# A change to a kernel

A Trainium2 kernel in raw Bass. Each change is traced through the code before it is run; then its result is given, and at the end why.

## The inputs

From the reference program:

~~~python
D_MODEL = 1024
BATCH = 1
SEQ = 512
DEPTH = 1
CHUNK = 64
Q_BLOCK = 128
NORM_EPS = 1e-6
MASK_VALUE = -1e30
TINY = 1e-30
MIX_WIDTH = D_MODEL
HGRN_HEADS = 4
HGRN_WIDTH = MIX_WIDTH // 4
HGRN_KEY_DIM = HGRN_WIDTH // HGRN_HEADS
HGRN_VAL_DIM = HGRN_WIDTH // HGRN_HEADS
POOL_WINDOWS = (2, 4, 8, 16)
POOL_GROUPS = len(POOL_WINDOWS)
POOL_WIDTH = MIX_WIDTH // 4
POOL_GROUP_DIM = POOL_WIDTH // POOL_GROUPS
FOX_HEADS = 8
FOX_WIDTH = MIX_WIDTH // 2
FOX_HEAD_DIM = FOX_WIDTH // FOX_HEADS
IN_WIDTHS = (HGRN_WIDTH, HGRN_WIDTH, HGRN_WIDTH, HGRN_WIDTH,
             POOL_WIDTH, POOL_WIDTH,
             FOX_WIDTH, FOX_WIDTH, FOX_WIDTH, FOX_WIDTH, FOX_HEADS)
IN_WIDTH = int(sum(IN_WIDTHS))
IN_SPLIT_POINTS = tuple(int(v) for v in np.cumsum(IN_WIDTHS)[:-1])
RWKV_HEAD = 64
RWKV_HEADS = D_MODEL // RWKV_HEAD
RWKV_DIM = RWKV_HEADS * RWKV_HEAD
DECAY_LORA = 64
ICLR_LORA = 64
GATE_LORA = 160
GN_EPS = 64e-5
RWKV_COLS = sum(RWKV_SPLIT)
NSA_HEAD = 64
CONV_W = 3
def setup_inputs(seed=0):
    out = dict(first_inputs(seed))
    for name, value in second_inputs(seed + 1).items():
        if name != "x":
            out[name + "_2"] = value
    return out
def setup_inputs(seed=0):
    import zlib
    import numpy as np
    out = dict(_drawn_inputs(seed))
    spreads = {}
    factors = {'rwkv_a0_2': 2.791, 'rwkv_ln_b_2': 4.801, 'cmp_pos_k_2': 8.0, 'ffn_conv_b_2': 4.124}
    for name, (base, spread) in spreads.items():
        noise = np.random.default_rng([zlib.crc32(name.encode()), seed]).standard_normal(out[name].shape)
        drawn = base * np.exp(spread * noise) if base else spread * noise
        out[name] = __import__('jax').numpy.asarray(drawn.astype(out[name].dtype))
    for name, factor in factors.items():
        out[name] = (out[name] * factor).astype(out[name].dtype)
    return out
~~~

## The kernel

This version passes the check below. Parts that the changes do not touch are left out, as marked.

~~~python
import concourse.bass as bass
from concourse import mybir
from contextlib import ExitStack
FP32 = mybir.dt.float32
FP32R = mybir.dt.float32r
ALU = mybir.AluOpType
ACT = mybir.ActivationFunctionType
AX = mybir.AxisListType
P = 128
T = 512
TT = T // P
D = 1024
KT = D // P
DH = 64
EPS = 1e-6
TINY = 1e-30
BIG_NEG, BIG_POS, FAR = -1e30, 1e30, 1e32
BANKS, FEW_BANKS = 8, 6
# ... lines 19 to 22 left out
D_FF = 2816
# ... lines 24 to 38 left out
PIECE = 1024
# ... lines 40 to 52 left out
P1 = ("fc0", "f0", "f1", "q0", "q1", "ga0", "ga1", "gb0", "gb1", "i", "gc0", "gc1", "gc2", "gc3",
# ... lines 54 to 56 left out
def build_program(nc, d, x_saved, out):
    with ExitStack() as ctx:
        sems = {}
        def sem(name):
            if name not in sems:
                sems[name] = ctx.enter_context(nc.semaphore(name))
            return sems[name]
# ... lines 64 to 67 left out
        stat = tensor("stat", 256)
# ... lines 69 to 77 left out
        def view(at, *dims, of=arena):
            n = words(dims)
            v = of[:, at:at + n]
            if len(dims) == 2:
                v = v.rearrange("p (a b) -> p a b", a=dims[0])
            elif len(dims) == 3:
                v = v.rearrange("p (a b c) -> p a b c", a=dims[0], b=dims[1])
            elif len(dims) == 4:
                v = v.rearrange("p (a b c e) -> p a b c e", a=dims[0], b=dims[1], c=dims[2])
            return v
# ... lines 88 to 105 left out
        ident, head_ones = cst("ident"), cst("head_ones")
        head_sel = head_ones[:, 0:P:DH]
        dist, causal = cst("dist"), cst("mask")
        x_tok = view(0, TT, D)
# ... lines 110 to 117 left out
        y_tok1 = view(at, TT, D)
        gain1 = view(at + 4096, D)
# ... lines 120 to 141 left out
        norm_1 = view(at, TT, D)
# ... lines 143 to 149 left out
        norm_2 = view(S0 + 16384, TT, D)
# ... lines 151 to 228 left out
        y_tok2 = view(at + 13312, TT, D)
        gain2 = view(at + 17408, D)
        act_t = named("act_t", S0 + FF_TILES * T, FF_TILES, T, dtype=FP32)
        act_hi, act_lo = named("act_hi", S0, FF_TILES, T), named("act_lo", S0 + FF_TILES * T, FF_TILES, T)
        norm_3 = view(S0, TT, D)
# ... lines 234 to 237 left out
        gain3 = view(at + 2056 + 3072, D)
        y_tok3 = view(8192, TT, D)
        base = {}
# ... lines 241 to 298 left out
        def job(*key):
# ... lines 300 to 380 left out
        def ra(q, kind, n=0):
# ... lines 382 to 389 left out
        def ps(j):
            return bank[bank_use(j)[0]][:, :]
        def wait_full(eng, j):
            b, n = bank_use(j)
            eng.wait_ge(full[b], n + 1)
        def wait_read(eng, j):
            b, n = bank_use(j)
            eng.wait_ge(free[b], n + 1)
        def claim(pe, j):
            b, n = bank_use(j)
            if n:
                pe.wait_ge(free[b], n)
            elif b >= FEW_BANKS:
                pe.wait_ge(sem("hg_taken"), b - FEW_BANKS + 1)
# ... lines 404 to 410 left out
        def add_use(loads, k, width, cuts, releases):
# ... lines 412 to 415 left out
            for (ks, cs), (how, value) in zip(cuts, releases):
                p = len(pieces)
                nk, nc_ = ks.stop - ks.start, cs.stop - cs.start
                hi = view((p % 2) * PIECE, nk, nc_, of=hi_ring)
                pieces.append((n, raw[:, ks, cs], raw_r[:, ks, cs], hi))
                released.append((how, value))
                if how == "job":
                    piece_of[value] = p
        def channels(job, *loads, apart=1):
# ... lines 425 to 441 stand in the diff
                        ends.append(("read", token_reads[0]))
                add_use([(0, src)], nk, width, cuts, ends)
                k += nk
            for i in range(TT - 1):
                piece_of[job + i] = piece_of[job + TT - 1]
# ... lines 447 to 453 left out
        tokens(base["p1", "i"], w1, 512, 256)
        for name, at_, pairs in (("gc", 3072, 2), ("u", 1024, 1), ("qc", 1536, 2), ("kc", 2048, 2)):
            for n in range(pairs):
# ... lines 457 to 463 stand in the diff
            for m, kind in ((1, "k"), (0, "r"), (2, "v")):
                channels(ra(q, kind), (0, cols(w2, 1024 * m + 256 * q, 1024 * m + 256 * q + 256)),
                         apart=ra(q, kind, 1) - ra(q, kind))
# ... lines 467 to 481 left out
        for hf in range(2):
            for m, (w, a) in enumerate(((w2, zg), (w2, zg + D), (d["w_branch_rwkv_2"], 0), (d["w_branch_nsa_2"], 0))):
                for n in range(2):
# ... lines 485 to 497 stand in the diff
        w_loaded = [sem(f"w_loaded{n}") for n in range(RAW_SLOTS)]
        w_hi, w_lo, w_read = sem("w_hi"), sem("w_lo"), sem("w_read")
        def wait_released(eng, p):
            how, value = released[p]
            if how == "job":
# ... lines 503 to 516 stand in the diff
            for dst, src in pairs:
                act.dma_start(dst, src).then_inc(sem("loaded_" + name), 16)
# ... lines 519 to 521 left out
        def have(eng, name, times=1):
            eng.wait_ge(sem("loaded_" + name), load_total[name] * times)
# ... lines 524 to 526 left out
        L_HG = plan_loads("hg", [(hg_masks, d["c_levels"]), (hg_reset, d["c_rwkv"][:, 1088:1600])])
# ... lines 528 to 569 left out
        ATT = {"fox": (0, FOX_HEADS * TT // 4, fox_quad, (fox_prob, fox_more), fox_pt),
# ... lines 571 to 577 left out
            return stat[:, 178 + 4 * (k % 3):182 + 4 * (k % 3)]
# ... lines 579 to 588 stand in the diff
                    wait_released(sp, [p for p in range(len(pieces)) if pieces[p][0] == n - RAW_SLOTS][-1])
# ... lines 590 to 601 stand in the diff
                ins.then_inc(full[bank_use(j)[0]], 1)
            def transposes(j, tiles, width=P):
                claim(pe, j)
                for i, t in enumerate(tiles):
                    ins = pe.transpose(ps(j)[:, i * P:(i + 1) * P], t, ident)
                fill(j, ins)
# ... lines 608 to 612 left out
            def take_piece():
                _, _, lo, hi = pieces[taken[0]]
# ... lines 615 to 632 stand in the diff
                        if k0 == 0:
# ... lines 634 to 650 stand in the diff
                def scores(s, b):
                    w = (s % TT + 1) * P
                    at_ = b * w if shared(s) else 0
                    last = b == 1 or not shared(s)
# ... lines 655 to 669 left out
                def turn(k, n):
                    units = turn_units(k, n)
                    pe.wait_ge(sem("probs_ready"), 4 * (done + k) + units[-1] + 1)
                    transposes(order["T", k, n], [unit(probs, 4 * k + m)[:, x * P:(x + 1) * P]
                                                  for m in units for x in range(k % TT + 1)])
                for s in range(quads + 3):
# ... lines 676 to 684 left out
                    if s >= 3:
# ... lines 686 to 697 left out
                        pe.wait_ge(sem("factors_ready"), done + k + 1)
                        for b in range(2):
                            for x in range(2):
                                ins = mm(ps(j)[x * DH:x * DH + DH, 256 + b * P:256 + (b + 1) * P],
                                         across(factors(k)[:, 2 * b + x:2 * b + x + 1]), ident)
                        fill(j, ins)
                    if s < len(between):
# ... lines 705 to 715 stand in the diff
                    pe.wait_ge(sem("forget_ready"), 2)
# ... lines 717 to 731 left out
            for name in P1:
# ... lines 733 to 736 left out
                        transposes(base["hk"] + n, [hg_k[:, n, c * P:(c + 1) * P] for c in range(TT)])
# ... lines 738 to 744 stand in the diff
                    c = STATE_AFTER[name]
# ... lines 746 to 748 left out
                    for i in range(TT):
                        wait_read(pe, base["p1", "i"] + i)
# ... lines 751 to 793 left out
            for name in P1:
                if name[0:2] in ("qc", "kc"):
                    wait_read(pe, base["p1", name])
            for i in range(TT):
                wait_read(pe, base["p1", "v"] + i)
# ... lines 799 to 809 stand in the diff
            heads = [(n, x, 2 * n + x, both[x]) for n in range(2) for x in range(2)]
            def pair_of_tiles(j, g, w, x):
                claim(pe, j)
# ... lines 813 to 818 left out
            def turned(j, g, w):
# ... lines 820 to 1131 left out
            for hf in range(2):
                for m, x in enumerate((h_both, h_both, (oa_hi, oa_lo), (ob_hi, ob_lo))):
                    if hf == 0 and m >= 2:
                        pe.wait_ge(sem("oa_lo" if m == 2 else "ob_lo"), KT)
# ... lines 1136 to 1151 stand in the diff
                ins.then_inc(act_step, 1)
                steps[0] += 1
                return steps[0]
            def run(o, i, f, **kw):
                return act.activation(o, i, f, **kw)
            def read(j, ins):
                ins.then_inc(free[bank_use(j)[0]], 1)
            def copy_out(j, o, scale=1.0, width=512, parts=slice(0, P)):
                wait_full(act, j)
                read(j, run(o, ps(j)[parts, 0:width], ACT.Copy, scale=scale))
            next_piece = [0]
            def stream_to(j, ahead=1):
                while next_piece[0] < min(piece_of[j] + 1 + ahead, len(pieces)):
                    p = next_piece[0]
                    next_piece[0] += 1
                    n, raw, _, hi = pieces[p]
                    act.wait_ge(w_loaded[n % RAW_SLOTS], loaded_at[n])
                    if p >= 2:
                        wait_released(act, p - 2)
                    run(hi, raw, ACT.Copy).then_inc(w_hi, 1)
            def hi_of(name, o, i):
                run(o, i, ACT.Copy).then_inc(sem(name + "_hi"), 1)
            def norm_hi(n, gain):
                for k in range(KT):
# ... lines 1176 to 1192 stand in the diff
            def attend(name, between=()):
                order = base[name]
                done, quads, _, probs, pt = ATT[name]
                def exponential(k, n):
                    wait_read(act, order["S", k, n])
                    prob = unit(probs, 4 * k + n)[:, 0:(k % TT + 1) * P]
                    run(prob, prob, ACT.Exp, scale=-1.0, bias=least(4 * k + n),
                        accum_out=sums(k)[:, n:n + 1]).then_inc(sem("probs_ready"), 1)
                def copy_turned(k, n):
                    units, w = turn_units(k, n), (k % TT + 1) * P
                    first, m = (4 * k + units[0]) % 8, len(units)
# ... lines 1204 to 1206 left out
                for s in range(quads + 2):
# ... lines 1208 to 1217 left out
                                copy_turned(s - 2, n)
# ... lines 1219 to 1229 stand in the diff
                    wait_full(act, base["hl", i - 2] + 3)
# ... lines 1231 to 1233 left out
            for name in P1:
                j = base["p1", name]
                stream_to(j)
                kind, n = name.rstrip("0123456789"), int(name[-1]) if name[-1].isdigit() else 0
                if name in SILU:
                    s = SILU_NO[name]
                    if s >= 2:
                        wait_read(act, base["p1", SILU_NAME[s - 2]])
# ... lines 1242 to 1265 left out
                if name == "q1":
# ... lines 1267 to 1271 left out
                    run(fc_e[0:8, :], fc_e[0:8, :], ACT.Ln, bias=1.0).then_inc(sem("fox_log"), 1)
                    run(hg_log, hg_log, ACT.Ln, bias=1.0).then_inc(sem("hg_logs"), 1)
# ... lines 1274 to 1284 left out
            for c in range(2):
                act.wait_ge(sem("hg_summed"), c + 1)
                run(hg_o[:, c, :], bank[6 + c][:, :], ACT.Copy).then_inc(sem("hg_taken"), 1)
            for c in range(2):
                act.wait_ge(sem("hg_taken"), c + 1)
                run(hg_sq[:, c, :], hg_o[:, c, :], ACT.Square).then_inc(sem("hg_squares"), 1)
            def hg_root():
                wait_read(act, base["fox"]["squares", 0])
                run(hg_stat, hg_stat, ACT.Sqrt).then_inc(sem("hg_root"), 1)
# ... lines 1294 to 1300 left out
            phase_loads(act, "y1", L_Y1)
            phase_loads(act, "x1", L_X1)
# ... lines 1303 to 1322 stand in the diff
                mixes[0] += 1
# ... lines 1324 to 1345 left out
            def y_out(q):
                o = y_q.rearrange("p c (n x v) -> p c n x v", n=2, x=2)
                for x in range(2):
                    j = J[q, "y", x]
                    wait_full(act, j)
                    read(j, run(o[:, :, :, x, :], ps(j).rearrange("p (c n v) -> p c n v", c=TT, n=2), ACT.Copy))
# ... lines 1352 to 1357 stand in the diff
                for kind, dst, bias in (("decay", lw_q, "w0"), ("a", av_q, "a0")):
                    for n in range(2):
                        j = J[q, kind, n]
# ... lines 1361 to 1363 left out
                run(t1_q[:, 0, :], k_q[:, 0, :], ACT.Square, scale=params("k_k", 2 * q)).then_inc(sem("kk_squares"), 1)
# ... lines 1365 to 1367 left out
                run(t1_q[:, 1, :], k_q[:, 1, :], ACT.Square, scale=params("k_k", 2 * q + 1)).then_inc(sem("kk_squares"), 1)
# ... lines 1369 to 1372 left out
                run(pm_q, b_q, ACT.Exp, bias=stat[:, 32:33], scale=LOG_DECAY).then_inc(sem("decays_ready"), 1)
# ... lines 1374 to 1378 left out
                run(kk_stat, kk_stat, ACT.Sqrt).then_inc(sem("kk_root"), 1)
# ... lines 1380 to 1500 left out
            for hf in range(2):
# ... lines 1502 to 1504 left out
                for m, dst in enumerate((sig_a, sig_b)):
                    for c in range(4):
# ... lines 1507 to 1510 left out
                        for k in (2 * c, 2 * c + 1) if hf == 0 else ():
                            if m == 0:
                                hi_of("ob", ob_hi[:, k, :], nsa_o[:, k, :])
                            else:
                                act.wait_ge(sem("ob_lo"), KT)
                                hi_of("oa", oa_hi[:, k, :], oa_t[:, k, :])
                for c in range(8):
# ... lines 1518 to 1520 left out
                        hi_of("m", m_hi[:, 4 * hf + c - 4, :], m_t[:, 4 * hf + c - 4, :])
# ... lines 1522 to 1532 stand in the diff
                for m in range(4):
                    u = 4 * n + m
                    stream_to(base["ff"] + u)
# ... lines 1536 to 1548 left out
                        hi_of("act", act_hi[:, m, :], act_t[:, m, :])
# ... lines 1550 to 1574 stand in the diff
                wait_read(pool, base["p1", f"u{c}"])
                after(pool.tensor_copy(pool_pad[:, c, 16:528], u_b[:, c, :]))
            have(pool, "start")
            for c in range(2):
# ... lines 1579 to 1584 left out
                else:
                    after(pool.tensor_tensor(a[:, 16:528], b[:, 16:528], b[:, 14:526], ALU.add))
                    after(pool.tensor_tensor(b[:, 16:528], a[:, 16:528], a[:, 12:524], ALU.add))
                    after(pool.tensor_tensor(a[up, 16:528], b[up, 16:528], b[up, 8:520], ALU.add))
# ... lines 1589 to 1598 stand in the diff
            def scale_output(q):
# ... lines 1600 to 1603 left out
            for q in range(4):
                if q:
                    scale_output(q - 1)
                def part(t, g):
# ... lines 1608 to 1610 left out
                for g in range(2):
                    pool.tensor_tensor(part(pw_even, g), part(low, g), over(m_blk, 8), ALU.mult).then_inc(
# ... lines 1613 to 1620 left out
                for m in range(2):
                    for g in range(2):
                        pool.tensor_tensor(part(e_m[m], g), part(low, g), over(m_e[:, m, :], 8), ALU.mult).then_inc(
# ... lines 1624 to 1630 left out
                after(pool.tensor_tensor(t16, v16, along(bonus, DH), ALU.mult))
                after(pool.tensor_tensor(t3_q, t3_q, over(ln_q[:, 1, :], TT), ALU.add))
# ... lines 1633 to 1649 stand in the diff
                ins.then_inc(dve_step, 1)
                steps[0] += 1
                return steps[0]
            def after(step):
                dve.wait_ge(dve_step, step)
            def then(ins):
                after(mark(ins))
            def read(j, ins):
                ins.then_inc(free[bank_use(j)[0]], 1)
            def tt(o, a, b, op):
                return dve.tensor_tensor(o, a, b, op)
            def stt(o, a, s, b, op0, op1):
                return dve.scalar_tensor_tensor(o, a, s, b, op0, op1)
            def ts(o, a, s1, s2=None, op0=ALU.mult, op1=None):
                if op1 is None:
                    return dve.tensor_scalar(o, a, s1, None, op0)
                return dve.tensor_scalar(o, a, s1, s2, op0, op1)
            next_piece = [0]
            def stream_to(j, ahead=1):
                while next_piece[0] < min(piece_of[j] + 1 + ahead, len(pieces)):
                    _, raw, raw_r, hi = pieces[next_piece[0]]
                    next_piece[0] += 1
                    dve.wait_ge(w_hi, next_piece[0])
                    tt(raw_r, raw, hi.bitcast(FP32), ALU.subtract).then_inc(w_lo, 1)
            def lo_of(name, n, o, i, hi):
                dve.wait_ge(sem(name + "_hi"), n + 1)
# ... lines 1676 to 1726 stand in the diff
                def minimum(s, n):
# ... lines 1728 to 1738 left out
                for s in range(quads + 4):
# ... lines 1740 to 1748 left out
                    if 0 <= s - 2 < quads:
                        dve.wait_ge(sem("probs_ready"), 4 * (done + s - 1))
# ... lines 1751 to 1759 stand in the diff
                if LEVELS[i] == 1:
# ... lines 1761 to 1789 left out
            def state_take(c):
# ... lines 1791 to 1794 left out
                if c == 0:
                    read(j, tt(hg_state[:, 0], p2, both, ALU.mult))
                    wait_read(dve, j)
                    ts(stat[:, 34:35], stat[:, 24:25], 1.0).then_inc(sem("hg_states"), 1)
# ... lines 1799 to 1868 left out
            def fox_finish(k, j):
# ... lines 1870 to 1875 left out
                if k % TT == TT - 1:
                    wait_read(dve, j)
                    ts(stat[:, 161:162], stat[:, 16:17], 1.0).then_inc(sem("mix_ready"), 1)
# ... lines 1879 to 1887 left out
            def hg_scale():
                dve.wait_ge(sem("hg_root"), 1)
                dve.reciprocal(hg_stat, hg_stat).then_inc(sem("hg_scale"), 1)
# ... lines 1891 to 1904 left out
            attend("fox", fox_bias, fox_factor, fox_finish, (hg_mean, hg_scale, hg_out, nothing, nothing, mix_low))
# ... lines 1906 to 1919 stand in the diff
                m = mixes[0]
# ... lines 1921 to 1923 left out
                stt(o, z_pad[:, m % 2, 0:512], mu, z_c[:, m % 2, :], ALU.mult, ALU.add).then_inc(sem("mixed"), 1)
# ... lines 1925 to 1927 left out
            ms, scale = stat[:, 56:72], stat[:, 72:88]
            def norm_sums(q):
                dve.wait_ge(sem("gn_squared"), q + 1)
                then(dve.reduce_sum(ms, by_16(sq_q), axis=AX.X))
                ts(ms, ms, 1.0 / DH, 64e-5, ALU.mult, ALU.add).then_inc(sem("gn_ms"), 1)
            def norm_scale(q):
                dve.wait_ge(sem("gn_root"), q + 1)
                then(dve.reciprocal(scale, ms))
# ... lines 1936 to 1941 stand in the diff
                o = t[:, 2 * g:2 * g + 2].rearrange("p c h x -> p (c h x)")
                read(j, tt(o, o, ps(j), ALU.add))
            stream_to(ra(0, "k"))
            for q in range(4):
# ... lines 1946 to 1969 left out
                dve.reciprocal(kk_stat, kk_stat).then_inc(sem("kk_scale"), 1)
# ... lines 1971 to 1985 left out
                by_tile = lambda t, n: t[:, n, :].rearrange("p (c t) -> p c t", c=TT)
# ... lines 1987 to 2121 left out
            def block_softmax(i):
# ... lines 2123 to 2137 left out
                by_tile = stat[:, 136:152].rearrange("p (y g x) -> p y g x", y=2, g=4)
# ... lines 2139 to 2177 left out
            ts(stat[:, 161:162], stat[:, 16:17], 1.0).then_inc(sem("nsa_o_ready"), 1)
            for hf in range(2):
# ... lines 2180 to 2193 left out
                for c in range(4):
# ... lines 2195 to 2205 left out
                    if 4 * hf + c:
# ... lines 2207 to 2216 stand in the diff
                    tile = 2 * n + m if m < 2 else FF_TILES + 2 * n + m - 2
# ... lines 2218 to 2224 left out
                    wait_read(dve, base["ff"] + u)
                    then(ts(o, z[:, 2:514], params("conv_w", cw + 2), params("conv_b", tile), ALU.mult, ALU.add))
                    then(stt(o, z[:, 1:513], params("conv_w", cw + 1), o, ALU.mult, ALU.add))
                    stt(o, z[:, 0:512], params("conv_w", cw), o, ALU.mult, ALU.add).then_inc(sem("conv_done"), 1)
# ... lines 2229 to 2236 left out
                if n:
                    for m in (2 * n - 2, 2 * n - 1):
# ... lines 2239 to 2246 stand in the diff
    p, t = np.arange(P)[:, None], np.arange(512)[None, :]
# ... lines 2248 to 2277 left out
    bias = -slopes.astype(f)[None, None, :, None] * (tok - (16 * n + 15.5).astype(f))[:, :, None, :]
    order = [8 * (h // 8) + 4 * (h % 2) + h // 2 % 4 for h in range(16)]
    bias = np.where(seen[:, :, None, :], bias, BIG_NEG).astype(f)[:, :, order, :]
# ... lines 2281 to 2284 left out
def _layouts(a):
# ... lines 2286 to 2290 left out
    def by_tile(v):
        return v.reshape(-1, P).T
    mu = a["rwkv_mu_2"][0]
    put("pre_norm", by_tile(a["pre_norm_g"][0]))
    put("mix_pre", by_tile(a["norm_mix_pre_2"][0]))
    put("ffn_pre", by_tile(a["norm_ffn_pre_2"][0]))
# ... lines 2297 to 2338 left out
~~~

## The check

Each version is built for the chip and then run in the instruction-level simulator with its race detector on. The run must end, and the outputs must be finite and agree with the reference within bounds. A version can fail by a data race, a semaphore race, a deadlock, NaN or inf, wrong values, a read of memory that it has not written, or a refusal by the build. The simulator fills memory that was never written with NaN and refuses most reads of bytes that still belong to an earlier tile.

## Change 1, to the kernel above

~~~diff
--- before.py
+++ after.py
@@ -425,17 +425,17 @@
             width = sum(src.shape[2] for _, src in loads)
             cuts = [(slice(0, KT), slice(a, min(a + P, width))) for a in range(0, width, P)]
             add_use(loads, KT, width, cuts, [("job", job + apart * n) for n in range(len(cuts))])
-        def tokens(job, w, a, width, rows=D):
+        def tokens(job, w, a, width, rows=D, by_tile=False):
             per_piece = PIECE // width
+            held = per_piece if by_tile else 0
             k = 0
             while k < rows // P:
                 nk = min(2 * per_piece, rows // P - k)
                 src = w[k * P:(k + nk) * P, a:a + width].rearrange("(k p) c -> p k c", p=P)
                 cuts = [(slice(x, x + per_piece), slice(0, width)) for x in range(0, nk, per_piece)]
-                last = k + nk == rows // P
                 ends = []
                 for n in range(len(cuts)):
-                    if last and n == len(cuts) - 1:
+                    if k + (n + 1) * per_piece + held >= rows // P:
                         ends.append(("job", job + TT - 1))
                     else:
                         token_reads[0] += 1
@@ -457,7 +457,7 @@
                 first_pair(name, 2 * n, at_)
         tokens(base["p1", "v"], w1, 2560, 512)
         for hf in range(2):
-            tokens(base["y1"] + 4 * hf, d["w_out"], 512 * hf, 512)
+            tokens(base["y1"] + 4 * hf, d["w_out"], 512 * hf, 512, by_tile=hf == 1)
         channels(base["lora"], (0, cols(w2, 3072, 3328)))
         channels(base["lora"] + 2, (0, cols(w2, RWKV_COLS - P, RWKV_COLS)))
         for q in range(4):
@@ -485,13 +485,13 @@
                     c0 = a + 512 * hf + 256 * n
                     channels(base["merge"] + 16 * hf + 4 * m + 2 * n, (0, cols(w, c0, c0 + 256)))
         for hf in range(2):
-            tokens(base["y2"] + 4 * hf, d["w_out_2"], 512 * hf, 512)
+            tokens(base["y2"] + 4 * hf, d["w_out_2"], 512 * hf, 512, by_tile=hf == 1)
         for n in range(11):
             for m in range(2):
                 channels(base["ff"] + 4 * n + 2 * m,
                          (0, cols(d["ffn_up_2"], D_FF * m + 256 * n, D_FF * m + 256 * n + 256)))
         for hf in range(2):
-            tokens(base["y3"] + 4 * hf, d["ffn_down_2"], 512 * hf, 512, rows=D_FF)
+            tokens(base["y3"] + 4 * hf, d["ffn_down_2"], 512 * hf, 512, rows=D_FF, by_tile=hf == 1)
         loaded_at = []
         for n, loads in enumerate(uses):
             loaded_at.append(16 * len(loads) + (loaded_at[n - RAW_SLOTS] if n >= RAW_SLOTS else 0))
@@ -503,14 +503,6 @@
                 wait_full(eng, value)
             else:
                 eng.wait_ge(w_read, value)
-        phase_done = sem("phase_done")
-        def counter():
-            count = [0]
-            def join(eng):
-                count[0] += 1
-                eng.drain().then_inc(phase_done, 1)
-                eng.wait_ge(phase_done, 4 * count[0])
-            return join
         x_in, x_out = [sem(f"x_in{i}") for i in range(TT)], sem("x_out")
         load_total = {}
         def phase_loads(act, name, pairs):
@@ -579,10 +571,15 @@
         def factors(k):
             return stat[:, 190 + 4 * (k % 3):194 + 4 * (k % 3)]
         mu_rest = stat[:, 224:251]
+        half_sum, half_mean, last_sum, post_rms, post_scale, x_sum, x_rms, x_scale = (
+            stat[:, a:a + TT] for a in (168, 172, 4, 8, 12, 0, 152, 156))
+        eps, junk_1 = stat[:, 218:219], stat[:, 219:220]
+        def pick(t, i):
+            return t[:, i:i + 1]
         block = ctx.enter_context(nc.Block())
         @block.sync
         def _(sp):
-            for i in (0, 2, 1, 3):
+            for i in range(TT):
                 sp.dma_start(x_tok[:, i, :], d["x"][i * P:(i + 1) * P, :]).then_inc(x_in[i], 16)
             for n, loads in enumerate(uses):
                 if n >= RAW_SLOTS:
@@ -590,12 +587,13 @@
                 for dst, src in loads:
                     sp.dma_start(dst, src).then_inc(w_loaded[n % RAW_SLOTS], 16)
             for i in range(TT):
-                sp.wait_ge(sem("result_ready"), i + 1)
-                sp.dma_start(out[i * P:(i + 1) * P, :], x_tok[:, i, :]).then_inc(sem("result_out"), 16)
-            sp.wait_ge(sem("result_out"), 16 * TT)
+                for hf in range(2) if i == TT - 1 else (None,):
+                    part = slice(0, D) if hf is None else slice(512 * hf, 512 * hf + 512)
+                    sp.wait_ge(sem("result_ready"), i + 1 + (hf or 0))
+                    sp.dma_start(out[i * P:(i + 1) * P, part], x_tok[:, i, part]).then_inc(sem("result_out"), 16)
+            sp.wait_ge(sem("result_out"), 16 * (TT + 1))
         @block.tensor
         def _(pe):
-            join = counter()
             def mm(o, w, x, first=True, last=True):
                 return pe.matmul(o, w, x, start=first, stop=last)
             def fill(j, ins):
@@ -615,18 +613,23 @@
                 taken[0] += 1
                 pe.wait_ge(w_lo, taken[0])
                 return hi, lo
-            def to_channels(j, x):
+            def to_channels(j, x, turned=None):
                 w = take_piece()
                 claim(pe, j)
                 for k in range(KT):
+                    if turned:
+                        wait_read(pe, base[turned] + k)
                     ins = mm3(ps(j)[0:w[0].shape[2], :], [v[:, k, :] for v in w], [v[:, k, :] for v in x],
                               k == 0, k == KT - 1)
                 fill(j, ins)
-            def to_tokens(j0, x, width, ready=None):
+            def to_tokens(j0, x, width, ready=None, by_tile=False):
                 k0, kt = 0, x[0].shape[1]
                 while k0 < kt:
-                    w = take_piece()
-                    k1 = k0 + w[0].shape[1]
+                    w = [take_piece()]
+                    nk = w[0][0].shape[1]
+                    if by_tile and k0 + 2 * nk == kt:
+                        w.append(take_piece())
+                    k1 = k0 + nk * len(w)
                     if ready:
                         pe.wait_ge(sem(ready), k1)
                     for i in range(TT):
@@ -634,17 +637,22 @@
                             claim(pe, j0 + i)
                         for k in range(k0, k1):
                             ins = mm3(ps(j0 + i)[:, 0:width], [v[:, k, i * P:(i + 1) * P] for v in x],
-                                      [v[:, k - k0, :] for v in w], k == 0, k == kt - 1)
+                                      [v[:, (k - k0) % nk, :] for v in w[(k - k0) // nk]], k == 0, k == kt - 1)
                         if k1 == kt:
                             fill(j0 + i, ins)
                     if k1 < kt:
                         ins.then_inc(w_read, 1)
                     k0 = k1
             def norm(n, xn):
-                pe.wait_ge(sem("norm_scaled"), n + 1)
-                pe.wait_ge(sem("norm_scaled_act"), n + 1)
-                for k in range(KT):
-                    transposes(base["n%d" % (n + 1)] + k, [xn[:, i, k * P:(k + 1) * P] for i in range(TT)])
+                jobs_ = [base["n%d" % (n + 1)] + k for k in range(KT)]
+                for i in range(TT):
+                    pe.wait_ge(sem("norm_scaled"), TT * n + i + 1)
+                    for k, j in enumerate(jobs_):
+                        if i == 0:
+                            claim(pe, j)
+                        ins = pe.transpose(ps(j)[:, i * P:(i + 1) * P], xn[:, i, k * P:(k + 1) * P], ident)
+                        if i == TT - 1:
+                            fill(j, ins)
             def attend(name, between=()):
                 order = base[name]
                 done, quads, quad, probs, pt = ATT[name]
@@ -705,11 +713,10 @@
                         between[s]()
             def project_out(name, x, ready):
                 for hf in range(2):
-                    to_tokens(base[name] + 4 * hf, x, 512, ready)
+                    to_tokens(base[name] + 4 * hf, x, 512, ready, hf == 1)
             h_both = (h_hi, h_lo)
             have(pe, "start")
             norm(0, norm_1)
-            join(pe)
             def level_products(i):
                 k, q = (k_a, q_a) if i == 0 else (hg_y[:, i % 2], hg_y[:, i % 2])
                 if i == 0:
@@ -738,7 +745,7 @@
                 elif name == "v":
                     to_tokens(base["p1", name], h_both, 512)
                 else:
-                    to_channels(base["p1", name], h_both)
+                    to_channels(base["p1", name], h_both, "n1" if name == P1[0] else None)
                 if name in LEVEL_AFTER:
                     level_products(LEVEL_AFTER[name])
                 if name in STATE_AFTER:
@@ -799,11 +806,9 @@
             pe.wait_ge(sem("fox_decay"), 1)
             attend("fox", (hg_squares, hg_spread))
             project_out("y1", (mix_hi, mix_lo), "mix_lo")
-            join(pe)
             norm(1, norm_2)
-            join(pe)
             for n in range(3):
-                to_channels(base["lora"] + n, h_both)
+                to_channels(base["lora"] + n, h_both, None if n else "n2")
             have(pe, "rwkv")
             pe.wait_ge(sem("lora_ready"), 1)
             both = (slice(0, DH), slice(DH, P))
@@ -1136,16 +1141,12 @@
                     for c in range(4):
                         to_channels(base["merge"] + 16 * hf + 4 * m + c, x)
             project_out("y2", (m_hi, m_lo), "m_lo")
-            join(pe)
             norm(2, norm_3)
-            join(pe)
             for n in range(4 * 11):
-                to_channels(base["ff"] + n, h_both)
+                to_channels(base["ff"] + n, h_both, None if n else "n3")
             project_out("y3", (act_hi, act_lo), "act_lo")
-            join(pe)
         @block.scalar
         def _(act):
-            join = counter()
             act_step = sem("act_step")
             steps = [0]
             def mark(ins):
@@ -1176,17 +1177,12 @@
                     j = base["n%d" % (n + 1)] + k
                     wait_full(act, j)
                     run(h_hi[:, k, :], ps(j), ACT.Copy, scale=params(gain, k)).then_inc(sem("h_hi"), 1)
-            def norm_tiles(n, xn):
-                for i in (2, 3):
-                    if n == 0:
-                        act.wait_ge(x_in[i], 16)
-                    ins = run(xn[:, i, :], x_tok[:, i, :], ACT.Square, accum_out=stat[:, i:i + 1])
-                ins.then_inc(sem("norm_squares"), 1)
-                root("norm", n, stat[:, 8:12], stat[:, 4:8])
-                act.wait_ge(sem("norm_rms"), n + 1)
-                for i in (2, 3):
-                    ins = run(xn[:, i, :], x_tok[:, i, :], ACT.Copy, scale=stat[:, 12 + i:13 + i])
-                ins.then_inc(sem("norm_scaled_act"), 1)
+            def x_root(n, i, xn):
+                run(xn[:, i, :], x_tok[:, i, :], ACT.Square, accum_out=pick(x_sum, i)).then_inc(sem("x_squared"), 1)
+                act.wait_ge(sem("x_squared"), TT * n + i + 1)
+                run(pick(x_rms, i), pick(x_sum, i), ACT.Sqrt, scale=1.0 / D, bias=eps).then_inc(sem("norm_root"), 1)
+            def load_roots():
+                run(junk_1, eps, ACT.Sqrt)
             def root(name, n, o, i):
                 act.wait_ge(sem(name + "_ms"), n + 1)
                 run(o, i, ACT.Sqrt).then_inc(sem(name + "_root"), 1)
@@ -1219,11 +1215,15 @@
                     if s < len(between):
                         between[s]()
             phase_loads(act, "start", L_START)
-            norm_tiles(0, norm_1)
-            stream_to(base["p1", "fc0"])
+            phase_loads(act, "hg", L_HG)
+            act.wait_ge(sem("eps_ready"), 1)
+            load_roots()
+            for i in range(TT):
+                act.wait_ge(x_in[i], 16)
+                x_root(0, i, norm_1)
+            stream_to(base["p1", "fc0"], 0)
+            have(act, "start")
             norm_hi(0, "pre_norm")
-            join(act)
-            phase_loads(act, "hg", L_HG)
             def level_exp(i):
                 y = hg_y[:, i % 2]
                 if LEVELS[i] == 1:
@@ -1303,20 +1303,34 @@
             for k in range(4, KT):
                 act.wait_ge(sem("mix_ready"), 1 + k // 2)
                 hi_of("mix", mix_hi[:, k, :], mix_t[:, k, :])
-            def residual(name, n, y):
-                for hf in range(2):
-                    for i in range(TT):
-                        stream_to(base[name] + 4 * hf + i)
-                        copy_out(base[name] + 4 * hf + i, y[:, i, hf * 512:(hf + 1) * 512])
-                root("post", n, stat[:, 8:12], stat[:, 4:8])
-            residual("y1", 0, y_tok1)
-            join(act)
+            def squares(name, n, hf, i, junk):
+                j = base[name] + 4 * hf + i
+                wait_full(act, j)
+                run(view(junk + 512 * i, 512), ps(j), ACT.Square, accum_out=pick(last_sum if hf else half_sum, i)).then_inc(
+                    sem("tile_squared"), 1)
+            def post_root(name, n, i, junk):
+                squares(name, n, 1, i, junk)
+                act.wait_ge(sem("half_ready"), n + 1)
+                act.wait_ge(sem("tile_squared"), 8 * n + 5 + i)
+                run(pick(post_rms, i), pick(last_sum, i), ACT.Sqrt, scale=1.0 / D, bias=pick(half_mean, i)).then_inc(
+                    sem("post_root"), 1)
+            def residual(name, n, junk, xn=None):
+                for i in range(TT):
+                    stream_to(base[name] + i)
+                    squares(name, n, 0, i, junk)
+                load_roots()
+                stream_to(base[name] + 4, 0)
+                for i in range(TT + 1):
+                    if i < TT:
+                        post_root(name, n, i, junk)
+                    if xn is not None and i:
+                        act.wait_ge(sem("x_ready"), TT * n + i)
+                        x_root(n + 1, i - 1, xn)
+            residual("y1", 0, 8192, norm_2)
+            stream_to(base["lora"], 0)
+            norm_hi(1, "mix_pre")
             act.dma_start(x_saved.rearrange("(i p) c -> p i c", p=P), x_tok).then_inc(x_out, 16)
             phase_loads(act, "rwkv", L_RW)
-            norm_tiles(1, norm_2)
-            norm_hi(1, "mix_pre")
-            act.wait_ge(x_out, 16)
-            join(act)
             mixes = [0]
             def to_mix(j, rest):
                 m = mixes[0]
@@ -1352,6 +1366,7 @@
             def mix_of(q, kind, n):
                 k = {"r": 0, "k": 8, "v": 16}[kind] + 2 * q + n
                 to_mix(J[q, kind, n], mu_rest[:, k:k + 1])
+            act.wait_ge(x_out, 16)
             mix_of(0, "k", 0)
             stream_to(J[0, "k", 1])
             for q in range(4):
@@ -1522,11 +1537,9 @@
                     if hf == 1 and c == 4:
                         wait_full(act, b0 + 11)
                         phase_loads(act, "y2", L_Y2)
-            residual("y2", 1, y_tok2)
-            join(act)
-            norm_tiles(2, norm_3)
+            residual("y2", 1, 4096, norm_3)
+            stream_to(base["ff"], 0)
             norm_hi(2, "ffn_pre")
-            join(act)
             phase_loads(act, "y3", L_Y3)
             act.wait_ge(sem("ff_pads"), 1)
             for n in range(11):
@@ -1550,25 +1563,15 @@
             for m in (FF_TILES - 2, FF_TILES - 1):
                 act.wait_ge(sem("act_ready"), m + 1)
                 hi_of("act", act_hi[:, m, :], act_t[:, m, :])
-            residual("y3", 2, y_tok3)
-            join(act)
+            residual("y3", 2, 4096)
         @block.gpsimd
         def _(pool):
-            join = counter()
             pool_step = sem("pool_step")
             steps = [0]
             def after(ins):
                 ins.then_inc(pool_step, 1)
                 steps[0] += 1
                 pool.wait_ge(pool_step, steps[0])
-            def gains(name, n, y, gain):
-                for hf in range(2):
-                    part = slice(hf * 512, (hf + 1) * 512)
-                    for i in range(TT):
-                        pool.wait_ge(sem("tile_squared"), 8 * n + 4 * hf + i + 1)
-                        pool.tensor_tensor(y[:, i, part], y[:, i, part], gain[:, part], ALU.mult).then_inc(
-                            sem("gained"), 1)
-            join(pool)
             pool.memset(pool_pad[:, :, 0:16], 0.0)
             pool.memset(pool_s[:, :, 0:16], 0.0)
             for c in range(2):
@@ -1589,10 +1592,7 @@
                     after(pool.tensor_copy(b[up, 16:528], a[up, 16:528]))
                 after(pool.tensor_tensor(b[:, 16:528], b[:, 16:528], inv_count[:, c, :], ALU.mult))
                 pool.tensor_tensor(b[:, 16:528], b[:, 16:528], u_b[:, c, :], ALU.subtract).then_inc(sem("pooled"), 1)
-            have(pool, "y1")
-            gains("y1", 0, y_tok1, gain1)
-            join(pool)
-            join(pool)
+            pool.wait_ge(sem("x_ready"), TT)
             pool.memset(g2_b[0:96, :], 0.0)
             pool.memset(z_pad[:, :, 0:2], 0.0).then_inc(sem("pads_zero"), 1)
             have(pool, "rwkv")
@@ -1633,17 +1633,10 @@
                 after(pool.tensor_tensor(t3_q, t3_q, g_q, ALU.mult))
                 pool.tensor_tensor(g_q, g_q, over(ln_q[:, 0, :], TT), ALU.mult).then_inc(sem("gates_ready"), 1)
             scale_output(3)
-            have(pool, "gain2")
-            gains("y2", 1, y_tok2, gain2)
-            join(pool)
-            join(pool)
+            pool.wait_ge(sem("x_ready"), 2 * TT)
             pool.memset(ff_pad[:, :, 0:2], 0.0).then_inc(sem("ff_pads"), 1)
-            have(pool, "y3")
-            gains("y3", 2, y_tok3, gain3)
-            join(pool)
         @block.vector
         def _(dve):
-            join = counter()
             dve_step = sem("dve_step")
             steps = [0]
             def mark(ins):
@@ -1676,51 +1669,41 @@
                 return tt(o, i, hi.bitcast(FP32), ALU.subtract)
             def lo_tile(name, n, o, i, hi):
                 lo_of(name, n, o[:, n, :], i[:, n, :], hi[:, n, :]).then_inc(sem(name + "_lo"), 1)
-            def inverse_root(name, n, ins, o, i):
-                ins.then_inc(sem(name + "_ms"), 1)
-                dve.wait_ge(sem(name + "_root"), n + 1)
-                return dve.reciprocal(o, i)
-            def sum_squares(junk, x, n):
-                return dve.tensor_tensor_reduce(out=junk, in0=x, in1=x, scale=1.0, scalar=0.0, op0=ALU.mult,
-                                                op1=ALU.add, accum_out=stat[:, n:n + 1])
-            def norm(n, xn, gain):
-                for i in range(2):
-                    if n == 0:
-                        dve.wait_ge(x_in[i], 16)
-                    m = mark(sum_squares(xn[:, i, :], x_tok[:, i, :], i))
-                after(m)
-                dve.wait_ge(sem("norm_squares"), n + 1)
-                ts(stat[:, 4:8], stat[:, 0:4], 1.0 / D, EPS, ALU.mult, ALU.add).then_inc(sem("norm_ms"), 1)
-                dve.wait_ge(sem("norm_root"), n + 1)
-                dve.reciprocal(stat[:, 12:16], stat[:, 8:12]).then_inc(sem("norm_rms"), 1)
-                dve.wait_ge(sem("norm_rms"), n + 1)
-                for i in range(2):
-                    ins = ts(xn[:, i, :], x_tok[:, i, :], stat[:, 12 + i:13 + i])
-                ins.then_inc(sem("norm_scaled"), 1)
-                if n == 0:
-                    stream_to(base["p1", "fc0"])
+            def scale_x(n, i, xn):
+                dve.wait_ge(sem("norm_root"), TT * n + i + 1)
+                then(dve.reciprocal(pick(x_scale, i), pick(x_rms, i)))
+                ts(xn[:, i, :], x_tok[:, i, :], pick(x_scale, i)).then_inc(sem("norm_scaled"), 1)
+            def norm_lo(n, gain):
                 for k in range(KT):
                     j = base["n%d" % (n + 1)] + k
                     wait_full(dve, j)
                     dve.wait_ge(sem("h_hi"), KT * n + k + 1)
                     read(j, stt(h_lo[:, k, :], ps(j), params(gain, k), h_hi[:, k, :].bitcast(FP32),
                                 ALU.mult, ALU.subtract))
-            def residual(name, n, y, done):
-                junk = 8192 if name == "y1" else 4096
-                for hf in range(2):
-                    stream_to(base[name] + 4 * hf)
-                    for i in range(TT):
-                        wait_read(dve, base[name] + 4 * hf + i)
-                        sum_squares(view(junk + 1024 * i + 512 * hf, 512), y[:, i, hf * 512:(hf + 1) * 512],
-                                    168 + 4 * hf + i).then_inc(sem("tile_squared"), 1)
-                dve.wait_ge(sem("tile_squared"), 8 * n + 8)
-                then(tt(stat[:, 0:4], stat[:, 168:172], stat[:, 172:176], ALU.add))
-                then(inverse_root("post", n, ts(stat[:, 4:8], stat[:, 0:4], 1.0 / D, EPS, ALU.mult, ALU.add),
-                                  stat[:, 12:16], stat[:, 8:12]))
+            def residual(name, n, y, gain, done, xn=None):
+                def with_gain(j, i, part):
+                    return tt(y[:, i, part], ps(j), gain[:, part], ALU.mult)
+                lo, hi = slice(0, 512), slice(512, D)
                 for i in range(TT):
-                    dve.wait_ge(sem("gained"), 8 * n + 5 + i)
-                    stt(x_tok[:, i, :], y[:, i, :], stat[:, 12 + i:13 + i], x_tok[:, i, :],
-                        ALU.mult, ALU.add).then_inc(done, 1)
+                    j = base[name] + i
+                    stream_to(j)
+                    dve.wait_ge(sem("tile_squared"), 8 * n + i + 1)
+                    read(j, with_gain(j, i, lo))
+                ts(half_mean, half_sum, 1.0 / D, EPS, ALU.mult, ALU.add).then_inc(sem("half_ready"), 1)
+                stream_to(base[name] + 4, 0)
+                for i in range(TT + 1):
+                    if i < TT:
+                        j = base[name] + 4 + i
+                        wait_full(dve, j)
+                        with_gain(j, i, hi)
+                        dve.wait_ge(sem("post_root"), TT * n + i + 1)
+                        read(j, dve.reciprocal(pick(post_scale, i), pick(post_rms, i)))
+                        wait_read(dve, j)
+                        for part in (lo, hi) if xn is None and i == TT - 1 else (slice(0, D),):
+                            stt(x_tok[:, i, part], y[:, i, part], pick(post_scale, i), x_tok[:, i, part],
+                                ALU.mult, ALU.add).then_inc(done, 1)
+                    if xn is not None and i:
+                        scale_x(n + 1, i - 1, xn)
             def attend(name, bias, factor, finish, between=()):
                 order = base[name]
                 done, quads, _, probs, _ = ATT[name]
@@ -1751,9 +1734,12 @@
                         factor(s - 2).then_inc(sem("factors_ready"), 1)
                     if s < len(between):
                         between[s]()
+            dve.memset(eps, EPS).then_inc(sem("eps_ready"), 1)
+            for i in range(TT):
+                scale_x(0, i, norm_1)
+            stream_to(base["p1", "fc0"], 0)
             have(dve, "start")
-            norm(0, norm_1, "pre_norm")
-            join(dve)
+            norm_lo(0, "pre_norm")
             have(dve, "hg")
             x8, a8, e8, l8, n8 = (v[0:8, :] for v in (fc_x, fc_abs, fc_e, fc_ls, fc_sum))
             def level_sub(i):
@@ -1906,14 +1892,14 @@
             for k in range(4, KT):
                 lo_tile("mix", k, mix_lo, mix_t, mix_hi)
             have(dve, "x1")
-            residual("y1", 0, y_tok1, sem("x_ready"))
-            join(dve)
-            norm(1, norm_2, "mix_pre")
+            have(dve, "y1")
+            residual("y1", 0, y_tok1, gain1, sem("x_ready"), norm_2)
+            stream_to(base["lora"], 0)
+            norm_lo(1, "mix_pre")
             dve.memset(stat[:, 32:33], MID)
             dve.memset(stat[:, 33:34], -MID)
             at_mu = PCOLS["mu_rkv"][0]
             ts(mu_rest, par[:, at_mu:at_mu + 27], -1.0, 1.0, ALU.mult, ALU.add).then_inc(sem("rest_ready"), 1)
-            join(dve)
             have(dve, "rwkv")
             mixes = [0]
             def mix(j, o, mu):
@@ -1936,6 +1922,8 @@
                 tt(by_16(y_q), by_16(y_q), along(scale, DH), ALU.mult).then_inc(sem("y_scaled"), 1)
             def mix_of(q, kind, n):
                 o, k = {"r": (r_q, 0), "k": (k_q, 8), "v": (v_q, 16)}[kind]
+                if (q, kind, n) == (0, "k", 0):
+                    dve.wait_ge(x_out, 16)
                 mix(J[q, kind, n], o[:, n, :], params("mu_rkv", k + 2 * q + n))
             def sum_into(j, g, t):
                 wait_full(dve, j)
@@ -2207,10 +2195,10 @@
                         lo_tile("m", 4 * hf + c - 1, m_lo, m_t, m_hi)
             lo_tile("m", KT - 1, m_lo, m_t, m_hi)
             have(dve, "y2")
-            residual("y2", 1, y_tok2, sem("x_ready"))
-            join(dve)
-            norm(2, norm_3, "ffn_pre")
-            join(dve)
+            have(dve, "gain2")
+            residual("y2", 1, y_tok2, gain2, sem("x_ready"), norm_3)
+            stream_to(base["ff"], 0)
+            norm_lo(2, "ffn_pre")
             for n in range(11):
                 for m in range(4):
                     u = 4 * n + m
@@ -2239,8 +2227,8 @@
                         lo_tile("act", m, act_lo, act_t, act_hi)
             for m in (FF_TILES - 2, FF_TILES - 1):
                 lo_tile("act", m, act_lo, act_t, act_hi)
-            residual("y3", 2, y_tok3, sem("result_ready"))
-            join(dve)
+            have(dve, "y3")
+            residual("y3", 2, y_tok3, gain3, sem("result_ready"))
 def _constants():
     import numpy as np
     f = np.float32
~~~

### Trace

1. Hunks in order.
- `tokens`: gains `by_tile`; alters `released`, `piece_of`, and the `w_read` totals.
- Second halves of y1, y2, y3 pass `by_tile=hf == 1`.
- `counter`/`join`/`phase_done` removed.
- New `stat` columns: 0:4, 4:8, 8:12, 12:16, 152:160, 168:176, 218, 219.
- Sync: x tiles in order 0..3; last result tile split in two DMAs.
- PE: `to_channels` waits on `turned` reads; `to_tokens` holds two pieces; `norm` becomes tile-major over eight PSUM jobs; joins go.
- ACT: `x_root`, `squares`, `post_root`, `load_roots` replace `norm_tiles` and the copy-out; the `x_out` wait moves.
- Pool: `gains` and joins go; two waits on `x_ready` come in.
- DVE: `scale_x`, `norm_lo` and a `residual` reading PSUM replace the old forms.

2. Does `by_tile` keep piece release consistent? `per_piece` is 1024 // 512 = 2. For y1 half 1, the rows give 8 k-tiles and the pieces end at 2, 4, 6, 8. The test `k + (n + 1) * per_piece + held >= rows // P` is 4, 6, 8, 10 against 8, so pieces 2 and 3 get "job". PE takes piece 0 (0 + 4 is not 8), piece 1 (2 + 4 is not 8), then at k0 = 4 takes both. `w_read` rises twice, once for each of pieces 0 and 1. For y3, 22 k-tiles: the hold begins at k0 = 18, and pieces ending at 20 and 22 have "job". The counts agree. The index `w[(k - k0) // nk]` takes 0, 0, 1, 1.

3. Can holding two pieces starve the ring of two? ACT writes piece p after `wait_released(act, p - 2)`. Piece 2 needs piece 0 and piece 3 needs piece 1, both released through `w_read` before the hold. The hold closes without a cycle.

4. Start of the kernel. DVE writes `eps` and increments `eps_ready`; ACT waits for 1. ACT waits `x_in[i]`, squares tile i, waits `x_squared` i + 1, takes the root and increments `norm_root`. DVE waits i + 1, inverts under `then`, scales and increments `norm_scaled`. Those chains are complete for i = 0..3 and do not need PE.

5. PE `norm(0, norm_1)`. The old code called `transposes` for k = 0..7, each doing `claim`, four transposes and `fill`, so job k was full before job k + 1 was claimed. The new loop is:
`for i in range(TT)` / `for k, j in enumerate(jobs_)` / `if i == 0: claim(pe, j)` / `if i == TT - 1: fill(j, ins)`.
All eight jobs must be claimed at i = 0, before any of them is filled at i = 3. Does n1 have eight separate banks?

6. The body of `bank_use` is left out, but `claim` is printed: `if n: pe.wait_ge(free[b], n)` and `elif b >= FEW_BANKS: pe.wait_ge(sem("hg_taken"), b - FEW_BANKS + 1)`, with `BANKS, FEW_BANKS = 8, 6`. A first use (n = 0) of bank 6 waits for `hg_taken` >= 1, of bank 7 for >= 2. ACT increments `hg_taken` at `run(hg_o[:, c, :], bank[6 + c][:, :], ACT.Copy)`, after the whole `for name in P1` loop and after `hg_summed`.

7. Suppose n1 did use bank 6 or 7. Its use would be the first, since n1 is the first PE work, and the old `transposes` passed through the same `claim`. PE would wait for `hg_taken` while ACT, in `norm_hi(0, ...)`, waited for the n1 transposes. The kernel above would hang, yet it passes. Therefore n1's eight jobs lie on banks 0..5, and at least two jobs reuse a bank with n >= 1.

8. With a rotation over six banks (the exact order is unseen), the first trip goes: i = 0, k = 0..5 claim banks 0..5 with n = 0 and transpose tile 0. At k = 6 the claim has n = 1 and waits `free[b] >= 1`. Who increments it? `norm_lo` on DVE does, at `read(j, stt(h_lo[:, k, :], ps(j), ...))`, after `wait_full(dve, j)` and `h_hi`; ACT produces `h_hi` after `wait_full(act, j)`. Both need `full[b] >= 1`, which comes only from `fill` at i = 3. PE has not left i = 0. Any other placement of eight jobs on six banks has the same earlier job unfilled. The cycle is PE on free, DVE on full or `h_hi`, ACT on full, and full on PE.

9. Could another increment meet that wait? No job precedes n1, and the P1 jobs are issued after `norm` on the same PE queue. The only n1 read is that in `norm_lo`. The wait cannot be met, on any schedule.

10. For n2 and n3 the question differs. By then `hg_taken` is complete and all eight banks may serve. Claims at i = 0 wait for the reads of y1, whose last is `read(j, dve.reciprocal(...))` at tile 3. That depends on `post_root`, produced by ACT without any PE work issued after y1's fills. If those phases rotate over eight banks, no cycle appears there; the left-out lines decide it.

11. New residual, second half. ACT does `wait_full(act, j)` and squares `ps(j)`. DVE does `wait_full(dve, j)` then `with_gain(j, i, hi)`, reading the same bank, with no wait on `tile_squared`; `post_root` is awaited only afterwards. The first half waits on `tile_squared`, so there the reads are apart. In the second half ScalarE and VectorE may read one bank × quadrant at once, which the Trainium skill's PSUM page lists as a collision even for read against read. That is a real suspicion for each of y1, y2, y3, reached much later than step 8.

12. Values in the residual: `half_mean` is half_sum/D + EPS, used as the bias of Sqrt with scale 1/D on `last_sum`, giving the right root. `half_ready` follows all four first-half `tile_squared` waits. `post_root` waits 8n + 5 + i, matching four plus i + 1 increments. The result DMAs wait 1, 2, 3, 4, 5, against five `result_ready` increments; 16 * 5 closes the end.

13. Pool memsets `pool_pad` at the start and `g2_b`, `z_pad` after `x_ready` >= 4, no longer behind a join. Whether they overlap `norm_1`, `norm_2` or `x_tok` depends on left-out addresses. The `x_saved` DMA reads `x_tok`; ACT and DVE both wait `x_out` at 16 at the first `mix_of`, while Pool does not. This remains open and also lies later, apart from the first memset.

14. Weighing: the claim cycle in n1 is met first after the input tiles and holds on every schedule, because six usable banks cannot hold eight open jobs. The possible bank collision in the second residual half is never reached. The forecast is that PE will stop at the claim of a reused bank with tile 0 only partly transposed, ACT and DVE will wait for full, and the run will end as a deadlock.

Verdict before the run: it deadlocks (chance of passing: 5 in 100).

### Result

The version deadlocked.

~~~text
DeadlockException: Deadlock detected!
simulate(): machine quiescent with 51 timeline(s) still parked — deadlock:
  core 0 I-12163: parked on SemWait { wait: SyncWait { sync_type: semaphore, id: 100, ant_name: Some("bank_full0"), wait_mode: sem_ge_imm, wait_value: Some(1), wait_reg: None }, receive_overhead_ns: 8 }
  core 0 I-14531: parked on SemWait { wait: SyncWait { sync_type: semaphore, id: 112, ant_name: Some("bank_free4"), wait_mode: sem_ge_imm, wait_value: Some(7), wait_reg: None }, receive_overhead_ns: 35 }
  core 0 I-14744: parked on SemWait { wait: SyncWait { sync_type: semaphore, id: 100, ant_name: Some("bank_full0"), wait_mode: sem_ge_imm, wait_value: Some(1), wait_reg: None }, receive_overhead_ns: 11 }
[cut]
~~~

## Trying a fix

Step 8 found it. Both `bank_full0` waits for 1 are the `wait_full` of ACT's `norm_hi` and DVE's `norm_lo`; `bank_free4` for 7 is likely Pool's wait on `u0`. PE's line is cut. Four open jobs at once fit six banks; all norms share the loop.

~~~diff
--- before.py
+++ after.py
@@ -646,12 +646,14 @@
             def norm(n, xn):
                 jobs_ = [base["n%d" % (n + 1)] + k for k in range(KT)]
-                for i in range(TT):
-                    pe.wait_ge(sem("norm_scaled"), TT * n + i + 1)
-                    for k, j in enumerate(jobs_):
-                        if i == 0:
-                            claim(pe, j)
-                        ins = pe.transpose(ps(j)[:, i * P:(i + 1) * P], xn[:, i, k * P:(k + 1) * P], ident)
-                        if i == TT - 1:
-                            fill(j, ins)
+                for k0 in range(0, KT, KT // 2):
+                    for i in range(TT):
+                        pe.wait_ge(sem("norm_scaled"), TT * n + i + 1)
+                        for k in range(k0, k0 + KT // 2):
+                            j = jobs_[k]
+                            if i == 0:
+                                claim(pe, j)
+                            ins = pe.transpose(ps(j)[:, i * P:(i + 1) * P], xn[:, i, k * P:(k + 1) * P], ident)
+                            if i == TT - 1:
+                                fill(j, ins)
             def attend(name, between=()):
                 order = base[name]
~~~

Jobs 0 to 3 are filled before job 4 is claimed, so ACT and DVE can read them and free the reused banks; every count stays as it was. This assumes four consecutive jobs have distinct banks. Hidden so far: Pool's early memsets and the `norm_3` writes during y2 may overlap live bytes at addresses left out, and ACT and DVE may read one bank together in the second residual half. A pass is somewhat likelier than not. Chance of passing: 62 in 100.

The patched version failed with a data race.

~~~text
PsumBankConflict: PSUM bank conflict (core 0): Activation READ(bank7) and the earlier DVE READ(bank7) both use PSUM bank 7, partitions 0-31, and nothing orders them: the earlier instruction is DVE instruction #255 and engine Activation is only synchronized with DVE instructions through #254. Two engines may not access one 2048-byte PSUM bank within the same 32-partition quadrant at the same time, reads included and whether or not their bytes overlap (here partitions 0-127 on DVE and 0-127 on Activation): the bank is one single-ported RAM per partition and the hardware does not arbitrate. On trn2 the NEFF runs to completion and NRT reports TRAINIUM_NC_ERROR_TYPE_PSUM_COLLISION (NRT_EXEC_COMPLETED_WITH_ERR, code 1004), a colliding read can return corrupted data and a colliding Activation or DVE write is mostly dropped; measured for every pairing of a PE write, an Activation read or write and a DVE read or write in one block, clean across quadrants and across banks. Order the two with a semaphore wait, or put them on different banks. (neuron-cc's scheduler fences such pairs, in a pass c
~~~

### A second try, on top of the first

The first fault is gone: the run passes n1, and a fault it hid now shows, the one of step 11. Bank 7 is read by ACT and, as instruction #255, by DVE, with ACT ordered only through #254. In the second half of `residual`, both engines wait for the same `full`; ACT's `squares` reads `ps(j)` while the change's `with_gain(j, i, hi)` reads it too, and DVE waits for ACT only afterwards, at `post_root`. #254 is likely the last streamed piece of y1, so #255 its tile 0. A repair can put DVE's read after ACT's. The count is four first-half squares plus i + 1: `8 * n + 5 + i`. One line before `with_gain` mends y1, y2 and y3; the first half and `norm_lo` already wait.

~~~diff
--- before.py
+++ after.py
@@ -1698,4 +1698,5 @@
                         j = base[name] + 4 + i
                         wait_full(dve, j)
+                        dve.wait_ge(sem("tile_squared"), 8 * n + 5 + i)
                         with_gain(j, i, hi)
                         dve.wait_ge(sem("post_root"), TT * n + i + 1)
~~~

ACT's square of tile i completes before DVE reads that bank, and `free` is still raised after both. No cycle arises: to reach that square ACT needs `half_ready` and, from tile 2 on, `x_ready` of tile i - 2, which DVE has already issued. ACT raises the count in order, so a later increment is harmless. The message is cut, but its pair is named. What remains are overlaps at left-out addresses, `norm_3` in y2 and Pool's memsets. Chance of passing: 70 in 100.

The patched version passed the check.

The pass confirms that both faults are cured, though no chip ran it and no run tested the second patch alone. Groups of four give up the single tile-major pass over eight jobs, also in n2 and n3, where the need is unproven; their distinct banks rest on the left-out `bank_use`. "To reach that square ACT needs `half_ready`" is false for tile 0: `squares(name, n, 1, i, junk)` precedes that wait. In y3 ACT does not need `x_ready` either, since `residual("y3", 2, 4096)` passes no `xn`.

## Why change 1 failed

Two rules decide the case. By the code's queue order, a claim must not wait for a read of a job whose fill comes later on the same queue; issuing each job's fill before the next claim had ensured that. By the Trainium skill's PSUM page, two engines' reads of one bank and quadrant need an order; in `residual` DVE formerly read the copies in `y`, not PSUM. A chip would hang on the first fault too (not run).

The trace in hindsight. The forecast was right, and by the true cause. Steps 5 to 9 decided it. Step 7 inferred the six banks from `claim` without the unseen `bank_use`, soundly. Step 8's rotation order was a guess, but its argument held for any placement.

Step 5 is false in "job k was full before job k + 1 was claimed": the fill was only issued first; completion could come later. The same correction applies to "Jobs 0 to 3 are filled before job 4 is claimed" in the first try. Step 1 is wrong to call all its `stat` columns new: the removed lines already used 0:16 and 168:176, so of those listed only 152:160, 218 and 219 appear in no printed line of the old code. Step 1 is also wrong that `piece_of` is altered: both held pieces name the same job, and the last piece still sets its entry.

Step 11's suspicion was a real second fault: once the deadlock was gone, the checker refused the unordered pair of reads. Step 10's doubt stays open, since the patched version claims four jobs at a time in n2 and n3 as well. Step 13's overlaps rest on left-out addresses; the pass shows none flagged.

To carry over. When a loop over jobs and tiles is swapped so that several PSUM jobs stay open, count the open jobs against the banks usable at that phase, and check that every claim's release can come before the fills still ahead on that queue. When two engines read the same quadrant of one PSUM bank, order the reads as well.
